# Addressing of the per-partition vector block and placement of the PE warm-up matmuls in a hybrid MoBA and differential attention layer

A Trainium2 kernel in raw Bass, reviewed for correctness before it was run.

## The reference

~~~python
import math
import jax, jax.numpy as jnp
from jax import lax
import numpy as np
D_MODEL = 1024
BATCH = 1
SEQ = 512
DEPTH = 1
HEAD_DIM = 64
MOBA_HEADS = D_MODEL // (2 * HEAD_DIM)
DIFF_HEADS = D_MODEL // (4 * HEAD_DIM)
MOBA_WIDTH = MOBA_HEADS * HEAD_DIM
DIFF_QK_WIDTH = DIFF_HEADS * 2 * HEAD_DIM
DIFF_V_DIM = 2 * HEAD_DIM
DIFF_WIDTH = DIFF_HEADS * DIFF_V_DIM
MIX_WIDTH = MOBA_WIDTH + DIFF_WIDTH
IN_PROJ_WIDTH = 3 * MOBA_WIDTH + 2 * DIFF_QK_WIDTH + DIFF_WIDTH
MOBA_BLOCK = 256
MOBA_TOPK = 3
MOBA_QCHUNK = 32
DENSE_QBLOCK = 128
FFN_HIDDEN = ((8 * D_MODEL + 3 * 256 - 1) // (3 * 256)) * 256
ROPE_THETA = 10000.0
RMS_EPS = 1e-6
kernel_name = "hymba_moba_diffattn_swiglu"
def rms_norm(x, gain):
    xf = x.astype(jnp.float32)
    xf = xf * lax.rsqrt(jnp.mean(xf * xf, axis=-1, keepdims=True) + RMS_EPS)
    return (xf * gain.astype(jnp.float32)).astype(x.dtype)
def rope_tables(seq, dim):
    inv = 1.0 / (ROPE_THETA ** (jnp.arange(0, dim, 2, dtype=jnp.float32) / dim))
    ang = jnp.arange(seq, dtype=jnp.float32)[:, None] * inv[None, :]
    ang = jnp.concatenate([ang, ang], axis=-1)
    return jnp.cos(ang), jnp.sin(ang)
def apply_rope(x, cos, sin):
    half = x.shape[-1] // 2
    rot = jnp.concatenate([-x[..., half:], x[..., :half]], axis=-1)
    return (x.astype(jnp.float32) * cos + rot.astype(jnp.float32) * sin).astype(x.dtype)
def moba_attention(q, k, v):
    B, H, S, D = q.shape
    s_pad = -(-S // MOBA_BLOCK) * MOBA_BLOCK
    pad = ((0, 0), (0, 0), (0, s_pad - S), (0, 0))
    q, k, v = jnp.pad(q, pad), jnp.pad(k, pad), jnp.pad(v, pad)
    nb = s_pad // MOBA_BLOCK
    top_k = min(MOBA_TOPK, nb)
    scale = D ** -0.5
    kb = k.reshape(B, H, nb, MOBA_BLOCK, D)
    vb = v.reshape(B, H, nb, MOBA_BLOCK, D)
    k_mean = jnp.mean(kb.astype(jnp.float32), axis=3).astype(k.dtype)
    b_ix = jnp.arange(B)[:, None, None, None]
    h_ix = jnp.arange(H)[None, :, None, None]
    C = MOBA_QCHUNK
    def chunk(c):
        start = c * C
        blk = start // MOBA_BLOCK
        qc = lax.dynamic_slice_in_dim(q, start, C, axis=2)
        gate = jnp.einsum('bhqd,bhnd->bhqn', qc, k_mean).astype(jnp.float32)
        gate = jnp.where(jnp.arange(nb) < blk, gate, -jnp.inf)
        _, sel = lax.top_k(gate, top_k)
        sel_valid = jnp.arange(top_k) < blk
        k_sel = kb[b_ix, h_ix, sel]
        v_sel = vb[b_ix, h_ix, sel]
        s_sel = jnp.einsum('bhqd,bhqrkd->bhqrk', qc, k_sel).astype(jnp.float32) * scale
        s_sel = jnp.where(sel_valid[:, None], s_sel, -jnp.inf)
        s_sel = s_sel.reshape(B, H, C, top_k * MOBA_BLOCK)
        k_own = lax.dynamic_index_in_dim(kb, blk, axis=2, keepdims=False)
        v_own = lax.dynamic_index_in_dim(vb, blk, axis=2, keepdims=False)
        s_own = jnp.einsum('bhqd,bhkd->bhqk', qc, k_own).astype(jnp.float32) * scale
        q_pos = start + jnp.arange(C)
        k_pos = blk * MOBA_BLOCK + jnp.arange(MOBA_BLOCK)
        s_own = jnp.where(k_pos[None, :] <= q_pos[:, None], s_own, -jnp.inf)
        p = jax.nn.softmax(jnp.concatenate([s_sel, s_own], axis=-1), axis=-1)
        p_sel = p[..., :top_k * MOBA_BLOCK].reshape(B, H, C, top_k, MOBA_BLOCK).astype(v.dtype)
        p_own = p[..., top_k * MOBA_BLOCK:].astype(v.dtype)
        return (jnp.einsum('bhqrk,bhqrkd->bhqd', p_sel, v_sel)
                + jnp.einsum('bhqk,bhkd->bhqd', p_own, v_own))
    outs = lax.map(chunk, jnp.arange(s_pad // C))
    out = outs.transpose(1, 2, 0, 3, 4).reshape(B, H, s_pad, D)
    return out[:, :, :S]
def diff_attention(q, k, v, lam):
    B, H, _, S, D = q.shape
    scale = D ** -0.5
    QB = DENSE_QBLOCK
    k_pos = jnp.arange(S)
    def qblock(i):
        start = i * QB
        qb = lax.dynamic_slice_in_dim(q, start, QB, axis=3)
        s = jnp.einsum('bhmqd,bhmkd->bhmqk', qb, k).astype(jnp.float32) * scale
        mask = k_pos[None, :] <= (start + jnp.arange(QB))[:, None]
        p = jax.nn.softmax(jnp.where(mask, s, -jnp.inf), axis=-1)
        a = p[:, :, 0] - lam * p[:, :, 1]
        return jnp.einsum('bhqk,bhkd->bhqd', a.astype(v.dtype), v)
    outs = lax.map(qblock, jnp.arange(S // QB))
    return outs.transpose(1, 2, 0, 3, 4).reshape(B, H, S, v.shape[-1])
def setup_inputs(seed: int = 0) -> dict:
    key = jax.random.key(seed)
    ks = jax.random.split(key, 17)
    f32 = jnp.float32
    def nrm(k, shape, scale):
        return jax.random.normal(k, shape, f32) * scale
    def gain(k, shape):
        return 1.0 + 0.02 * jax.random.normal(k, shape, f32)
    L = DEPTH
    return {
        "x": jax.random.normal(ks[0], (BATCH, SEQ, D_MODEL), f32),
        "attn_norm": gain(ks[1], (L, D_MODEL)),
        "w_in": nrm(ks[2], (L, D_MODEL, IN_PROJ_WIDTH), D_MODEL ** -0.5),
        "moba_q_norm": gain(ks[3], (L, HEAD_DIM)),
        "moba_k_norm": gain(ks[4], (L, HEAD_DIM)),
        "diff_q_norm": gain(ks[5], (L, HEAD_DIM)),
        "diff_k_norm": gain(ks[6], (L, HEAD_DIM)),
        "lambda_q1": nrm(ks[7], (L, HEAD_DIM), 0.1),
        "lambda_k1": nrm(ks[8], (L, HEAD_DIM), 0.1),
        "lambda_q2": nrm(ks[9], (L, HEAD_DIM), 0.1),
        "lambda_k2": nrm(ks[10], (L, HEAD_DIM), 0.1),
        "diff_subln": gain(ks[11], (L, DIFF_V_DIM)),
        "w_out": nrm(ks[12], (L, MIX_WIDTH, D_MODEL), MIX_WIDTH ** -0.5),
        "ffn_norm": gain(ks[13], (L, D_MODEL)),
        "w_gate": nrm(ks[14], (L, D_MODEL, FFN_HIDDEN), D_MODEL ** -0.5),
        "w_up": nrm(ks[15], (L, D_MODEL, FFN_HIDDEN), D_MODEL ** -0.5),
        "w_down": nrm(ks[16], (L, FFN_HIDDEN, D_MODEL), FFN_HIDDEN ** -0.5),
    }
def reference(x, attn_norm, w_in, moba_q_norm, moba_k_norm, diff_q_norm, diff_k_norm,
              lambda_q1, lambda_k1, lambda_q2, lambda_k2, diff_subln, w_out,
              ffn_norm, w_gate, w_up, w_down):
    B, S, _ = x.shape
    cos, sin = rope_tables(S, HEAD_DIM)
    splits = [MOBA_WIDTH, 2 * MOBA_WIDTH, 3 * MOBA_WIDTH,
              3 * MOBA_WIDTH + DIFF_QK_WIDTH, 3 * MOBA_WIDTH + 2 * DIFF_QK_WIDTH]
    for l in range(DEPTH):
        lambda_init = 0.8 - 0.6 * math.exp(-0.3 * l)
        h = rms_norm(x, attn_norm[l])
        proj = jnp.einsum('bsd,de->bse', h, w_in[l])
        mq, mk, mv, dq, dk, dv = jnp.split(proj, splits, axis=-1)
        mq = rms_norm(mq.reshape(B, S, MOBA_HEADS, HEAD_DIM), moba_q_norm[l]).transpose(0, 2, 1, 3)
        mk = rms_norm(mk.reshape(B, S, MOBA_HEADS, HEAD_DIM), moba_k_norm[l]).transpose(0, 2, 1, 3)
        mv = mv.reshape(B, S, MOBA_HEADS, HEAD_DIM).transpose(0, 2, 1, 3)
        mq, mk = apply_rope(mq, cos, sin), apply_rope(mk, cos, sin)
        moba_out = moba_attention(mq, mk, mv)
        moba_out = moba_out.transpose(0, 2, 1, 3).reshape(B, S, MOBA_WIDTH)
        dq = rms_norm(dq.reshape(B, S, DIFF_HEADS, 2, HEAD_DIM), diff_q_norm[l]).transpose(0, 2, 3, 1, 4)
        dk = rms_norm(dk.reshape(B, S, DIFF_HEADS, 2, HEAD_DIM), diff_k_norm[l]).transpose(0, 2, 3, 1, 4)
        dv = dv.reshape(B, S, DIFF_HEADS, DIFF_V_DIM).transpose(0, 2, 1, 3)
        dq, dk = apply_rope(dq, cos, sin), apply_rope(dk, cos, sin)
        lam = (jnp.exp(jnp.sum(lambda_q1[l].astype(jnp.float32) * lambda_k1[l].astype(jnp.float32)))
               - jnp.exp(jnp.sum(lambda_q2[l].astype(jnp.float32) * lambda_k2[l].astype(jnp.float32)))
               + lambda_init)
        diff_out = diff_attention(dq, dk, dv, lam)
        diff_out = rms_norm(diff_out, diff_subln[l]) * (1.0 - lambda_init)
        diff_out = diff_out.transpose(0, 2, 1, 3).reshape(B, S, DIFF_WIDTH)
        mixed = jnp.concatenate([moba_out, diff_out], axis=-1)
        x = x + jnp.einsum('bse,ed->bsd', mixed, w_out[l])
        h = rms_norm(x, ffn_norm[l])
        g = jnp.einsum('bsd,df->bsf', h, w_gate[l])
        u = jnp.einsum('bsd,df->bsf', h, w_up[l])
        x = x + jnp.einsum('bsf,fd->bsd', jax.nn.silu(g) * u, w_down[l])
    return x
_drawn_inputs = setup_inputs
def setup_inputs(seed=0):
    import zlib
    import numpy as np
    out = dict(_drawn_inputs(seed))
    spreads = {}
    factors = {'attn_norm': 2.757,
     'moba_q_norm': 8.0,
     'moba_k_norm': 8.0,
     'diff_q_norm': 4.857,
     'diff_k_norm': 4.754,
     'lambda_k1': 2.926,
     'lambda_q2': 7.528,
     'lambda_k2': 8.0,
     'diff_subln': 4.741,
     'ffn_norm': 4.152}
    for name, (base, spread) in spreads.items():
        noise = np.random.default_rng([zlib.crc32(name.encode()), seed]).standard_normal(out[name].shape)
        drawn = base * np.exp(spread * noise) if base else spread * noise
        out[name] = __import__('jax').numpy.asarray(drawn.astype(out[name].dtype))
    for name, factor in factors.items():
        out[name] = (out[name] * factor).astype(out[name].dtype)
    return out
~~~

## The kernel before

This version read memory that it had not written, or went out of bounds:

~~~text
RuntimeError: Attempt to read data for sbuf tensor small_57 (id: 14) accessed memory that's potentially conflicting with
  - vectors_and_x_by_dim_65 (line 88, 
~~~

Parts that the change does not touch are left out, as marked.

~~~python
from contextlib import ExitStack
import concourse.bass as bass
from concourse import mybir
ALU = mybir.AluOpType
ACT = mybir.ActivationFunctionType
AX = mybir.AxisListType
F32 = mybir.dt.float32
F32R = mybir.dt.float32r
U32 = mybir.dt.uint32
P = 128
SEQ = 512
D = 1024
FFN = 2816
HEAD = 64
EPS = 1e-6
BLOCK = 256
TT = SEQ // P
KT = D // P
PAIRS = 8
MOBA_PAIRS = 4
FT = FFN // P
LAMBDA_INIT = 0.8 - 0.6 * 1.0
Q_GAIN, K_GAIN = KT, KT + PAIRS
RSQRT_OPS = 9
CUBIC = 3.0 / 8.0
RSQRT_MAGIC = 0x5F3759DF
MASKED = -(2.0 ** 127)
WARM = 12
VISITS = ((0, 1), (2,), (3,))
NV = len(VISITS)
FIRST_HALF, SECOND_HALF = slice(0, D // 2), slice(D // 2, D)
NVEC = 32
X_CHUNKS = ((0,), (1,), (2, 3), (4, 5), (6, 7))
def score_at(qt):
    return 2 * P if qt == 0 else 0
OUT_BANKS = ((0, 1, 7, 2), (4, 5, 6, 3))
G_OUT = 3 * PAIRS
G_FFN = G_OUT + KT
G_DOWN = G_FFN + 2 * FT
TILES = G_DOWN + FT
UNITS = FT // 2
HALF = SEQ // 2
KTH = KT // 2
SLOTS = 4
assert FT % 2 == 0
assert SEQ // BLOCK == 2, "MoBA is causal attention for two blocks only"
RING3 = G_OUT + 3
LOADS_BEFORE = (RING3 // 3 + 1, RING3 // 3 + 1, RING3 // 3 + 1, 2)
assert RING3 % 4 == 3
def gate_order():
    order = [(role, 0) for role in ROLES]
    for u in range(1, UNITS):
        order += [("Q1", u)] + [("Q4", u - 1)] * (u > 1) + [("Q2", u)] + [("Q3", u - 1)] * (u > 1)
        order += [("Q6", u), ("Q5", u), ("Q7", u)]
    return order + [("Q4", UNITS - 1), ("Q3", UNITS - 1)]
ROLES = ("B11", "B21", "B12", "B22")
ORDER = gate_order()
PLACE = {q: n for n, q in enumerate(ORDER)}
PRODUCTS = len(ORDER)
AGAIN = SLOTS
FIRST = ((4, 0, 0), (4, 1, 1), (5, 0, 2), (5, 1, 3), (2, 0, 0), (2, 1, 1), (3, 0, 2), (3, 1, 3))
SUM_ORDER = [(u, n) for u in range(1, UNITS) for n in (1, 2, 3, 4)]
SUM_AT = {s: n + 1 for n, s in enumerate(SUM_ORDER)}
def done(n):
    return n + AGAIN + 1
DOWN = ("P1", "P2", "P5", "P6", "P3", "P7", "P4")
CHUNKS = (UNITS + 1) // 2
STEPS = len(DOWN) * CHUNKS
HOMES = {("B11", c): c for c in range(CHUNKS)} | {("B21", c): 6 + c for c in range(CHUNKS)} | {
    ("B22", c): (12, 13, 6, 7, 8, 9)[c] for c in range(CHUNKS)}
SUM_HALF = UNITS // 2 + 1
def step_at(q, c):
    return DOWN.index(q) * CHUNKS + c
def chunk_pairs(c):
    return min(2, UNITS - 2 * c)
def tenant(home, role):
    return 1 + (role == "B22" and home in (6, 7, 8, 9))
def build(nc, x, xt, wt, gain2, lams, ident_in, mask_in, cos_in, sin_in, out):
    with ExitStack() as ctx:
        cursor = [16512]
        def place(name, shape, dt, at=None):
            n = 4
            for s in shape[1:]:
                n *= s
            if at is None:
                at = cursor[0]
                cursor[0] += n
            return nc.alloc_sbuf_tensor_at(name, shape, dt, offset=at), at
        def sem(name):
            return ctx.enter_context(nc.semaphore(name))
        X, _ = place("residual", [P, TT, D], F32)
        RAW, _ = place("w_raw", [P, 4, D], F32)
        WH, at_wh = place("w_hi", [P, 4, D], F32R)
        WL, at_wl = place("w_lo", [P, 4, D], F32R)
        ident, _ = place("ident", [P, P], F32)
        mask, _ = place("mask", [P, P], F32)
        cosT, at_cos = place("cos", [P, SEQ], F32)
        sinT, _ = place("sin", [P, SEQ], F32)
        small, _ = place("small", [P, 256], F32)
        QG, at_tmp = place("q_gained", [P, SEQ], F32)
        QR, _ = place("q_rotated", [P, SEQ], F32)
        QS, _ = place("q_roped", [P, SEQ], F32)
        KG, _ = place("k_gained", [P, SEQ], F32)
        KR, _ = place("k_rotated", [P, SEQ], F32)
        KS, _ = place("k_roped", [P, SEQ], F32)
        VT, _ = place("v_by_dim", [P, SEQ], F32)
        XA, _ = place("vectors_and_x_by_dim", [P, NVEC + 6 * SEQ], F32, at_tmp - 4 * NVEC)
        C1, _ = place("q1_kept", [P, SEQ], F32, at_tmp)
        V3, _ = place("q167_kept", [P, SEQ], F32, at_tmp + 2048)
        V2A, _ = place("q16_kept_0", [P, SEQ], F32, at_tmp + 2 * 2048)
        G0, _ = place("gate_first", [P, SEQ], F32, at_tmp + 3 * 2048)
        T1, _ = place("w_sum_1", [P, D], F32, at_tmp + 4 * 2048)
        U1, _ = place("up_second", [P, SEQ], F32, at_tmp + 6 * 2048)
        WO, _ = place("w_out_parts", [P, 2, D], F32R, at_tmp)
        KB = 1024
        SHIFT = 320
        H1, r0 = place("h_parts", [P, KT, 2, SEQ], F32R)
        MIX, r1 = place("mixed_parts", [P, KT, 2, SEQ], F32R)
        SC, _ = place("h2_sum_parts", [P, 5, 2, KTH, HALF], F32R, r0 + SHIFT)
        LATE = [place(f"down_raw_{n}", [P, D], F32, r0 + (4 * n if n < 5 else 34) * KB)[0] for n in range(6)]
        SN, _ = place("hidden_sums", [P, UNITS, HALF], F32, r0 + 22 * KB)
        RAW1, _ = place("w_raw_odd", [P, 4, D], F32, r0 + 40 * KB + SHIFT)
        G1, _ = place("gate_second", [P, SEQ], F32, r0 + 56 * KB + SHIFT)
        U0, _ = place("up_first", [P, SEQ], F32, r0 + 58 * KB + SHIFT)
        V2B, _ = place("q16_kept_1", [P, SEQ], F32, r0 + 60 * KB + SHIFT)
        HID, _ = place("hidden", [P, FT, SEQ], F32, r0 + 62 * KB + SHIFT)
        A1, _ = place("h2_first_parts", [P, 2, KT, HALF], F32R, r0 + 106 * KB + SHIFT)
        AR, _ = place("hidden_parts", [P, SLOTS, 2, SEQ], F32R, r0 + 106 * KB + 512)
        T2, _ = place("w_sum_2", [P, D], F32, at_cos)
        V2 = (V2A, V2B)
        r2 = r1 + 32 * KB
        VF, _ = place("v_turned", [P, TT, P], F32, r2)
        QF, _ = place("q_ready", [P, SEQ], F32, r2 + 8 * KB)
        KF, _ = place("k_ready", [P, SEQ], F32, r2 + 10 * KB)
        SQQ, _ = place("q_squared", [P, SEQ], F32, r2 + 16 * KB)
        SQK, _ = place("k_squared", [P, SEQ], F32, r2 + 18 * KB)
        MSR, _ = place("mean_square_rows", [P, SEQ], F32, r2 + 2 * KB)
        KBC, _ = place("k_rstd_spread", [P, TT, 2, HEAD], F32, r2 + 20 * KB)
        ON, _ = place("o_normed", [P, TT, P], F32, r2 + 22 * KB)
        LAM0, _ = place("lambda_in", [P, 4 * HEAD], F32, r2 + 22 * KB)
        HN2, _ = place("h2_normed", [P, TT, D], F32, r2)
        JUNK2, _ = place("squares2", [P, D], F32, r2 + 16 * KB)
        G2, _ = place("ffn_gain", [P, D], F32, r2 + 20 * KB)
        r3 = r2 + 24 * KB
        H2R, _ = place("h2_by_dim", [P, KT, SEQ], F32, r3)
        SR, _ = place("h2_sums", [P, 4, KTH, HALF], F32, r2 + 2 * KB + SHIFT)
        PT, _ = place("probsT", [P, 2, TT, SEQ], F32, r3)
        JUNK, _ = place("squares", [P, 2, D], F32, r3 + 16 * KB)
        XB, _ = place("x_by_dim_last", [P, 2 * SEQ], F32, r3)
        ZERO, _ = place("zeros", [P, P], F32, r2)
        PR0, _ = place("probs_0", [P, 2, SEQ], F32, at_wh + 3 * 4 * D)
        PR1, _ = place("probs_1", [P, 2, SEQ], F32, at_wl + 3 * 4 * D)
        PR = (PR0, PR1)
        VEC = small[:, 256 - NVEC:256]
        IND = VEC[:, 26:28]
        NA = small[:, 32:48]
        NY = small[:, 64:80]
        NZ = small[:, 80:96]
        RQ = small[:, 96:104]
        SUM = small[:, 104:112]
        RS = small[:, 112:120]
        MX = small[:, 120:128]
        NB = small[:, 128:136]
        SS = small[:, 136:140]
        SO = small[:, 140:144]
        LP = small[:, 144:148]
        MLAM = small[:, 148:149]
        SUBG = small[:, 149:150]
        NL = small[:, 152:156]
        S2 = small[:, 156:160]
        EX = small[:, 160:176]
        EO = small[:, 176:180]
        XR = small[:, 180:184]
        ps = ctx.enter_context(nc.psum_tensor("ps", [P, 8, SEQ], F32))
        x_in = [sem(f"x_in{t}") for t in range(TT)]
        ident_in_s = sem("ident_in")
        xt_in = [sem(f"x_by_dim_in{c}") for c in range(len(X_CHUNKS))]
        half_in = [sem(f"w_half_in{j}") for j in range(2)]
        half_hi, half_lo = sem("w_half_hi_ready"), sem("w_half_lo_ready")
        zero_s = sem("zeros_ready")
        rope_in = sem("rope_in")
        misc_in = sem("misc_in")
        gain2_in = sem("gain2_in")
        raw_in = [sem(f"raw_in{s}") for s in range(4)]
        raw1_in = [sem(f"raw_odd_in{s}") for s in range(4)]
        sums_w = sem("w_sums_ready")
        c_hi = sem("product_hi_ready")
        c_lo = sem("product_lo_ready")
        c_used = sem("product_done")
        h2r_s = sem("h2_evacuated")
        a1_hi, a1_lo = sem("h2_first_hi_ready"), sem("h2_first_lo_ready")
        a2_hi, a2_lo = sem("h2_second_hi_ready"), sem("h2_second_lo_ready")
        ring_used = sem("out_ring_used")
        sa_s, ss2_s, ss3_s, ss4_s = sem("h2_sum_a"), sem("h2_sum_2"), sem("h2_sum_3"), sem("h2_sum_4")
        sc_hi, sc_lo = sem("h2_sum_hi_ready"), sem("h2_sum_lo_ready")
        c1_s, v2_s, v3_s = sem("q1_kept"), sem("q16_kept"), sem("q167_kept")
        g0_s, u1_s, u0_s = sem("gate_first_sum"), sem("up_second_sum"), sem("up_first_sum")
        sg0_s, sg1_s = sem("silu_first"), sem("silu_second")
        hid_s = sem("hidden_half")
        w_hi = sem("w_hi_ready")
        w_lo = sem("w_lo_ready")
        w_used = sem("w_used")
        x_sq = sem("x_squared")
        x_sq_dve = sem("x_squared_dve")
        x_newton = sem("x_newton_step")
        qk_newton = sem("qk_newton_step")
        o_newton = sem("o_newton_step")
        h2_newton = sem("h2_newton_step")
        ex_ready = sem("eps_scaled")
        xr_s = sem("x_rstd_kept")
        s2_s = sem("residual_squared")
        hn = sem("h2_normed")
        hh = sem("h_hi_ready")
        hl = sem("h_lo_ready")
        lam_dot = sem("lambda_dots")
        lam_exp = sem("lambda_exps")
        lam_step = sem("lambda_step")
        lam_s = sem("lambda_ready")
        q_ev = sem("q_evacuated")
        k_ev = sem("k_evacuated")
        v_ev = sem("v_evacuated")
        q_rot = sem("q_rotated_in")
        k_rot = sem("k_rotated_in")
        q_step = sem("q_rope_step")
        k_step = sem("k_rope_step")
        kn_s = sem("k_normed")
        ms_s = sem("mean_squares")
        msr_s = sem("mean_square_rows")
        msr_ev = sem("mean_square_rows_evacuated")
        rq_s = sem("q_scale_ready")
        kbc_s = sem("k_rstd_spread_ready")
        kb_s = sem("k_rstd_turned")
        v_turn = sem("v_turned")
        vf_s = sem("v_turned_ready")
        sc_s = sem("scores_ready")
        masked = sem("scores_masked")
        mx_s = sem("max_found")
        nb_s = sem("bias_ready")
        ex_s = sem("exp_ready")
        rs_s = sem("sums_inverted")
        lr_s = sem("map1_scale_ready")
        eo_s = sem("o_eps_ready")
        pn_s = sem("probs_normed")
        pt_s = sem("probs_turned")
        pt_ev = sem("probsT_ready")
        pv_s = sem("heads_out")
        o_sq = sem("o_squared")
        on_s = sem("o_normed_ready")
        o_turn = sem("o_turned")
        mh_s, ml_s = sem("mixed_hi_ready"), sem("mixed_lo_ready")
        wo_s = sem("out_rows")
        res = sem("residual_added")
        h2_turned = sem("h2_turned")
        ah_s, al_s = sem("hidden_hi_ready"), sem("hidden_lo_ready")
        late_in = [sem(f"down_raw_in{n}") for n in range(6)]
        tb_added = [sem(f"down_sum_added{c}") for c in range(CHUNKS)]
        t3_added = [sem(f"down_raw_added{c}") for c in range(CHUNKS)]
        s1_s, s2_s_, s3_s, s4_s = (sem(f"hidden_sum_{n}") for n in (1, 2, 3, 4))
        x11a_s, x12a_s, x22a_s = sem("p1_added"), sem("p16_taken"), sem("p5_added")
        x21a_s = sem("p167_added")
        y_done = sem("down_rows")
        y_add = sem("output_added")
        stored = sem("stored")
        def x_by_dim(k):
            return XA[:, NVEC + k * SEQ:NVEC + (k + 1) * SEQ] if k < 6 else XB[:, (k - 6) * SEQ:(k - 5) * SEQ]
        def chunk_of(k):
            return next(c for c, ks in enumerate(X_CHUNKS) if k in ks)
        def from_(t, n):
            return not isinstance(t, int) or t >= n
        def turned(t, qt, a, moba):
            if moba:
                return t * 8 + (2 * qt + a + 1)
            return t * 4 + (4 * MOBA_PAIRS + qt + 1)
        def turned_at(qt, moba):
            return 3 * P if moba and qt == 0 else 0
        def maps(moba):
            return range(2) if moba else range(1)
        def unit_raw(u, role):
            return (RAW, RAW1)[u % 2][:, ROLES.index(role)]
        def unit_raw_wait(engine, u, role):
            n = ROLES.index(role)
            if u % 2:
                engine.wait_ge(raw1_in[n], 16 * (u // 2 + 1))
            else:
                engine.wait_ge(raw_in[n], 16 * (LOADS_BEFORE[n] + u // 2 + 1))
        def down_raw(role, c):
            home = HOMES[role, c]
            where = (RAW1, RAW)[home // 4][:, home % 4] if home < 8 else LATE[home - 8][:]
            return where[:, 0:chunk_pairs(c) * SEQ]
        def down_raw_sem(role, c):
            home = HOMES[role, c]
            return (raw1_in, raw_in)[home // 4][home % 4] if home < 8 else late_in[home - 8]
        def down_raw_wait(engine, role, c):
            home = HOMES[role, c]
            odd = UNITS // 2
            before = 0 if home >= 8 else odd if home < 4 else LOADS_BEFORE[home % 4] + UNITS - odd
            engine.wait_ge(down_raw_sem(role, c), 16 * (before + tenant(home, role)))
        def down_rows(role, c):
            g = G_DOWN + 4 * c + (role in ("B21", "B22"))
            m = (role in ("B12", "B22")) * SEQ
            return wt[g:g + 2 * chunk_pairs(c) - 1:2, :, m:m + SEQ].rearrange("f p n -> p f n")
        def down_source(q, c):
            return down_raw({"P1": "B11", "P5": "B11", "P6": "B11", "P4": "B11", "P2": "B21", "P3": "B22",
                             "P7": "B22"}[q], c)
# ... lines 305 to 332 left out
        def _(sp):
# ... lines 334 to 343 left out
            def load_x(c):
                first, last = X_CHUNKS[c][0], X_CHUNKS[c][-1]
                if c == 0:
                    sp.dma_start(XA[:, 0:NVEC + SEQ], xt[:, 0:NVEC + SEQ]).then_inc(xt_in[c], 16)
                elif last < 6:
                    cs = slice(NVEC + first * SEQ, NVEC + (last + 1) * SEQ)
                    sp.dma_start(XA[:, cs], xt[:, cs]).then_inc(xt_in[c], 16)
                else:
                    sp.dma_start(XB[:], xt[:, NVEC + 6 * SEQ:NVEC + 8 * SEQ]).then_inc(xt_in[c], 16)
            def load_half(j):
                sp.dma_start(RAW[:, j, FIRST_HALF], wt[j, :, FIRST_HALF]).then_inc(half_in[j], 16)
# ... lines 355 to 446 left out
        def _(act):
# ... lines 448 to 479 left out
            def evacuate(p, j, bank, SQ, G, ev, col, evs, o_used):
# ... lines 481 to 486 left out
                if from_(p, 1):
                    act.wait_ge(evs, p * 3)
                nc.scalar.activation(G[:], ps[:, bank], ACT.Copy, scale=VEC[:, bass.ds(p + col, 1)]).then_inc(ev, 1)
            def q_evac(p, o_used):
                evacuate(p, 0, 0, SQQ, QG, q_ev, Q_GAIN, q_step, o_used)
# ... lines 492 to 504 left out
            def exps(t, v, moba):
                act.wait_ge(nb_s, t * NV + (v + 1))
                for qt in VISITS[v]:
                    W = (qt + 1) * P
# ... lines 509 to 548 left out
            def h_hi(k):
                act.wait_ge(xt_in[chunk_of(k)], 16)
                nc.scalar.activation(H1[:, k, 0], x_by_dim(k), ACT.Copy, scale=VEC[:, k:k + 1]).then_inc(hh, 1)
            def early_hi(j, half):
                act.wait_ge(half_in[j] if half == FIRST_HALF else raw_in[j], 16)
# ... lines 554 to 773 left out
        def _(dve):
# ... lines 775 to 886 left out
            def norm(t, v, moba):
# ... lines 888 to 897 left out
                for qt in VISITS[v]:
                    W = (qt + 1) * P
# ... lines 900 to 917 left out
            def mix_lo(t, moba):
# ... lines 919 to 922 left out
                else:
                    nc.vector.scalar_tensor_tensor(out=MIX[:, t, 1], in0=ps[:, 6], scalar=SUBG,
                                                   in1=MIX[:, t, 0].bitcast(F32), op0=ALU.mult,
                                                   op1=ALU.subtract).then_inc(ml_s, 1)
            nc.vector.memset(ZERO[:], 0.0).then_inc(zero_s, 1)
            def h_lo(k):
                dve.wait_ge(hh, k + 1)
                nc.vector.scalar_tensor_tensor(out=H1[:, k, 1], in0=x_by_dim(k), scalar=VEC[:, k:k + 1],
                                               in1=H1[:, k, 0].bitcast(F32), op0=ALU.mult,
                                               op1=ALU.subtract).then_inc(hl, 1)
# ... lines 933 to 967 left out
            for j in range(2):
# ... lines 969 to 972 left out
                nc.vector.tensor_reduce(LP[:, j:j + 1], LAM0[:, 2 * j * HEAD:(2 * j + 1) * HEAD], AX.X,
                                        ALU.add).then_inc(lam_dot, 1)
            nc.vector.tensor_scalar(SUBG, VEC[:, 24:25], 1.0 - LAMBDA_INIT, None, ALU.mult)
            dve.wait_ge(lam_exp, 1)
            step(nc.vector.tensor_tensor(MLAM, LP[:, 3:4], LP[:, 2:3], ALU.subtract), lam_step, 3)
# ... lines 978 to 1265 left out
                    hidden_sum_2(2)
                if s == step_at("P6", 2):
                    hidden_sum_4(1)
                if s == step_at("P6", 3):
                    fold("P5", 1, 1, 4, ALU.add, x22a_s)
                if s == step_at("P6", 5):
                    hidden_sum_4(2)
                if s == step_at("P3", 3):
                    fold("P6", 0, 1, 0, ALU.subtract, x12a_s)
                if s == step_at("P7", 3):
                    dve.wait_ge(x12a_s, 1)
                    fold("P3", 0, 1, 4, ALU.add, y_add)
                if s == step_at("P4", 3):
                    dve.wait_ge(x22a_s, 1)
                    fold("P7", 1, 1, 0, ALU.subtract, y_add)
                    fold("P7", 1, 0, 0, ALU.add, x21a_s)
            dve.wait_ge(x21a_s, 1)
            for t in range(2):
                dve.wait_ge(y_done, t + 1)
                at = (slice(None), 2 + t, slice(0, SEQ))
                nc.vector.tensor_tensor(X[at], ps[:, 6 + t], X[at], ALU.add).then_inc(y_add, 1)
        @block.tensor
        def _(pe):
            def product(dst, lh, ll, rh, rl, start, stop):
                nc.tensor.matmul(dst, lh, rh, start=start, stop=False, skip_group_check=True)
                nc.tensor.matmul(dst, lh, rl, start=False, stop=False, skip_group_check=True)
                return nc.tensor.matmul(dst, ll, rh, start=False, stop=stop, skip_group_check=True)
            def project(p, n):
                j, k = divmod(n, KT)
                early = not from_(p, 1) and j < 2
                if early and k == 0:
                    pe.wait_ge(half_hi, j + 1)
                    pe.wait_ge(half_lo, j + 1)
                if k == (KTH if early else 0):
                    pe.wait_ge(w_hi, p * 3 + (j + 1))
                    pe.wait_ge(w_lo, p * 3 + (j + 1))
                if k == 0:
                    if j == 0 and from_(p, 1):
                        pe.wait_ge(v_ev, p)
                    if j == 1 and from_(p, 1):
                        pe.wait_ge(k_ev, p * 2)
                    if j == 2:
                        pe.wait_ge(q_ev, p * 2 + 2)
                if j == 0 and not from_(p, 1):
                    pe.wait_ge(hh, k + 1)
                    pe.wait_ge(hl, k + 1)
                w = slice(k * P, (k + 1) * P)
                ins = product(ps[:, j % 2], WH[:, j, w], WL[:, j, w], H1[:, k, 0], H1[:, k, 1], k == 0, k == KT - 1)
                if k == KT - 1:
                    ins.then_inc(w_used, 1)
            def mean_square_rows(p):
                pe.wait_ge(k_ev, p * 2 + 1)
                if from_(p, 1):
                    pe.wait_ge(vf_s, p)
                for at, SQ in ((slice(0, 2), SQQ), (slice(HEAD, HEAD + 2), SQK)):
                    ins = nc.tensor.matmul(ps[at, 7], IND, SQ[:], start=True, stop=True, skip_group_check=True)
                ins.then_inc(msr_s, 1)
            def mean_squares(p):
                pe.wait_ge(msr_ev, p + 1)
                rows = HEAD + 2
                for tt in range(TT):
                    ins = nc.tensor.transpose(ps[:, 7, tt * P:tt * P + rows], MSR[0:rows, tt * P:(tt + 1) * P],
                                              ident[0:rows, 0:rows])
                ins.then_inc(ms_s, 1)
            def spread_k(p):
                pe.wait_ge(kbc_s, p + 1)
                for tt in range(TT):
                    ins = nc.tensor.transpose(ps[:, 7, tt * P:(tt + 1) * P],
                                              KBC[:, tt].rearrange("p a e -> p (a e)"), ident[:])
                ins.then_inc(kb_s, 1)
            def turn_v(t):
                pe.wait_ge(v_ev, t + 1)
                pe.wait_ge(kn_s, t + 1)
                for tt in range(TT):
                    ins = nc.tensor.transpose(ps[:, 7, tt * P:(tt + 1) * P], VT[:, tt * P:(tt + 1) * P], ident[:])
                ins.then_inc(v_turn, 1)
            def scores(t, v):
                first = VISITS[v][0]
                if v == 0:
                    pe.wait_ge(q_step, t * 3 + 3)
                    pe.wait_ge(kn_s, t + 1)
                if from_(t, 1) or v >= 1:
                    pe.wait_ge(ex_s, t * 8 + 2 * first)
                rows = (slice(0, HEAD), slice(HEAD, P))
                for qt in VISITS[v]:
                    W = (qt + 1) * P
                    at = score_at(qt)
                    for a in range(2):
                        ins = nc.tensor.matmul(ps[:, 2 + a, at:at + W], QF[rows[a], qt * P:W], KF[rows[a], 0:W],
                                               start=True, stop=True, skip_group_check=True)
                ins.then_inc(sc_s, 1)
            def turn_p(t, qt, moba):
                for a in maps(moba):
                    n = turned(t, qt, a, moba)
                    pe.wait_ge(pn_s, n)
                    if moba and qt == 1:
                        if from_(t, 1):
                            pe.wait_ge(pt_ev, n - 4)
                    elif from_(t, 1) or qt >= 1:
                        pe.wait_ge(pt_ev, n - 2)
                    bank, at = 4 + (a if moba else qt % 2), turned_at(qt, moba)
                    for kt in range(qt + 1):
                        ins = nc.tensor.transpose(ps[:, bank, at + kt * P:at + (kt + 1) * P],
                                                  PR[qt % 2][:, a, kt * P:(kt + 1) * P], ident[:])
                    ins.then_inc(pt_s, 1)
            def heads_out(t, part, moba):
                if part == 0:
                    pe.wait_ge(pt_ev, turned(t, TT - 1, 1 if moba else 0, moba))
                    pe.wait_ge(vf_s, t + 1)
                    if from_(t, 1):
                        pe.wait_ge(ml_s, t)
                if moba:
                    for kt in (2 * part, 2 * part + 1):
                        qs = slice(kt * P, SEQ)
                        for a in range(2):
                            rows = slice(a * HEAD, (a + 1) * HEAD)
                            ins = nc.tensor.matmul(ps[rows, 6, qs], VF[:, kt, rows], PT[:, a, kt, qs], start=kt == 0,
                                                   stop=kt == TT - 1, skip_group_check=True)
                else:
                    for qt in ((0, 1, 2), (3,))[part]:
                        qs = slice(qt * P, (qt + 1) * P)
                        for kt in range(qt + 1):
                            ins = nc.tensor.matmul(ps[:, 6, qs], PT[:, 0, kt, qs], VF[:, kt], start=kt == 0,
                                                   stop=kt == qt, skip_group_check=True)
                if part == 1:
                    ins.then_inc(pv_s, 1)
            def turn_o(t):
                pe.wait_ge(on_s, t - (MOBA_PAIRS - 1))
                for qt in range(TT):
                    ins = nc.tensor.transpose(ps[:, 6, qt * P:(qt + 1) * P], ON[:, qt], ident[:])
                ins.then_inc(o_turn, 1)
            def w_out(half, tt, k):
                cs = slice((k % 2) * SEQ, (k % 2 + 1) * SEQ)
                g = G_OUT + KT // 2 * half + k // 2
                if half == 1:
                    wh, wl = H1[:, k, 0], H1[:, k, 1]
                elif g < RING3:
                    wh, wl = WH[:, k // 2, cs], WL[:, k // 2, cs]
                else:
                    wh, wl = WO[:, 0, cs], WO[:, 1, cs]
                pe.wait_ge(w_lo, g + 1)
                pe.wait_ge(ml_s, k + 1)
                qs = slice(tt * P, (tt + 1) * P)
                ins = product(ps[:, OUT_BANKS[half][tt]], MIX[:, k, 0, qs], MIX[:, k, 1, qs], wh, wl, k == 0, k == KT - 1)
                if (half, tt, k) == (0, TT - 1, KT - 3):
                    ins.then_inc(ring_used, 1)
                if k == KT - 1:
                    ins.then_inc(wo_s, 1)
            pe.wait_ge(zero_s, 1)
            for n in range(WARM):
                nc.tensor.matmul(ps[:, 0, 0:P], ZERO[:], ZERO[:], start=True, stop=True)
            for n in (*range(0, 4), *range(8, 12), *range(4, 8), *range(12, 16)):
                project(0, n)
            pe.wait_ge(hl, KT)
            project(0, 16)
            pe.wait_ge(ident_in_s, 16)
            mean_square_rows(0)
            for n in range(17, 19):
                project(0, n)
            mean_squares(0)
            for n in range(19, 24):
                project(0, n)
            def filler(p):
                done = [0]
                def fill(n):
                    for m in range(done[0], done[0] + n):
                        project(p, m)
                    done[0] += n
                return fill
            def out_filler():
                done = [0]
                def fill(n):
                    for m in range(done[0], done[0] + n):
                        tt, k = (m % 2, m // 2) if m < 12 else (2, m - 12) if m < 18 else (m - 18, 6)
                        if (tt, k) == (0, 0):
                            pe.wait_ge(v_ev, PAIRS)
                            pe.wait_ge(k_ev, 2 * PAIRS)
                        if (tt, k) == (2, 0):
                            pe.wait_ge(vf_s, PAIRS)
                        w_out(0, tt, k)
                    done[0] += n
                return fill
            fill = filler(1)
            spread_k(0)
            fill(2)
            scores(0, 0)
            turn_v(0)
            fill(5)
            scores(0, 1)
            turn_p(0, 0, True)
            turn_p(0, 1, True)
            fill(5)
            scores(0, 2)
            turn_p(0, 2, True)
            fill(5)
            turn_p(0, 3, True)
            mean_square_rows(1)
            fill(3)
            mean_squares(1)
            fill(4)
            spread_k(1)
            heads_out(0, 0, True)
            heads_out(0, 1, True)
            scores(1, 0)
            turn_v(1)
            with pe.Fori(1, MOBA_PAIRS) as t:
                fill = filler(t + 1)
                fill(6)
                scores(t, 1)
                turn_p(t, 0, True)
                turn_p(t, 1, True)
                fill(5)
                scores(t, 2)
                turn_p(t, 2, True)
                fill(6)
                turn_p(t, 3, True)
                mean_square_rows(t + 1)
                fill(3)
                mean_squares(t + 1)
                fill(4)
                spread_k(t + 1)
                heads_out(t, 0, True)
                heads_out(t, 1, True)
                scores(t + 1, 0)
                turn_v(t + 1)
            fill = filler(5)
            fill(6)
            scores(4, 1)
            turn_p(4, 0, False)
            turn_p(4, 1, False)
            fill(5)
            scores(4, 2)
            turn_p(4, 2, False)
            fill(6)
            turn_p(4, 3, False)
            mean_square_rows(5)
            fill(3)
            mean_squares(5)
            fill(4)
            spread_k(5)
            heads_out(4, 0, False)
            heads_out(4, 1, False)
            scores(5, 0)
            turn_v(5)
            with pe.Fori(MOBA_PAIRS + 1, PAIRS - 1) as t:
                fill = filler(t + 1)
                fill(6)
                scores(t, 1)
                turn_p(t, 0, False)
                turn_p(t, 1, False)
                fill(5)
                scores(t, 2)
                turn_p(t, 2, False)
                turn_o(t - 1)
                fill(6)
                turn_p(t, 3, False)
                mean_square_rows(t + 1)
                fill(3)
                mean_squares(t + 1)
                fill(4)
                spread_k(t + 1)
                heads_out(t, 0, False)
                heads_out(t, 1, False)
                scores(t + 1, 0)
                turn_v(t + 1)
            fill = out_filler()
            fill(6)
            scores(7, 1)
            turn_p(7, 0, False)
            turn_p(7, 1, False)
            fill(5)
            scores(7, 2)
            turn_p(7, 2, False)
            turn_o(6)
            fill(6)
            turn_p(7, 3, False)
            fill(4)
            heads_out(7, 0, False)
            heads_out(7, 1, False)
            for k in range(6):
                w_out(0, 3, k)
            for k in range(4):
                w_out(1, 0, k)
            turn_o(PAIRS - 1)
            for k in range(4, 6):
                w_out(1, 0, k)
            w_out(0, 3, 6)
            for tt in range(TT):
                w_out(0, tt, 7)
            def turn_h2(tt):
                pe.wait_ge(hn, tt + 1)
                if tt == 0:
                    pe.wait_ge(res, TT)
                else:
                    pe.wait_ge(h2r_s, tt)
                for k in range(KT):
                    ins = nc.tensor.transpose(ps[:, k // 4, (k % 4) * P:(k % 4 + 1) * P], HN2[:, tt, k * P:(k + 1) * P],
                                              ident[:])
                ins.then_inc(h2_turned, 1)
            for tt in range(TT):
                for k in range(6 if tt == 0 else 0, KT):
# ... lines 1567 to 1646 left out
            TAIL = 2
# ... lines 1648 to 1669 left out
def kernel(**inputs):
# ... lines 1671 to 1692 left out
    for p in range(PAIRS):
        kind = "moba" if p < MOBA_PAIRS else "diff"
        vec[:, 8 + p] = _np.tile(a[kind + "_q_norm"][0], 2)
        vec[:, 16 + p] = _np.tile(a[kind + "_k_norm"][0], 2)
# ... lines 1697 to 1700 left out
    cos = _np.tile(_np.cos(ang), (4, 1)).astype(f32)
    sin = _np.tile(_np.concatenate([-_np.sin(ang), _np.sin(ang)]), (2, 1)).astype(f32)
# ... lines 1703 to 1718 left out
    args = [nc.dram_tensor(n, v.shape, _mybir.dt.from_np(v.dtype), kind="ExternalInput").ap() for n, v in arrays.items()]
    out = nc.dram_tensor("out", (TT, P, D), _mybir.dt.float32, kind="ExternalOutput").ap()
# ... lines 1721 to 1724 left out
~~~

## The change

The small vectors (norm gains, sub-norm gain, indicator columns) arrive in the same DMA as the first block of x by dimension, so the kernel reads them through the tensor which that DMA writes, `XA`. The warm-up matmuls that raise the PE clock move from bank 0 to bank 7 and step over its four 128-column quarters. They then leave zeros in the whole bank that the mean-square rows use first.

~~~diff
--- before.py
+++ after.py
@@ -150,9 +150,9 @@
         ZERO, _ = place("zeros", [P, P], F32, r2)
         PR0, _ = place("probs_0", [P, 2, SEQ], F32, at_wh + 3 * 4 * D)
         PR1, _ = place("probs_1", [P, 2, SEQ], F32, at_wl + 3 * 4 * D)
         PR = (PR0, PR1)
-        VEC = small[:, 256 - NVEC:256]
+        VEC = XA[:, 0:NVEC]
         IND = VEC[:, 26:28]
         NA = small[:, 32:48]
         NY = small[:, 64:80]
         NZ = small[:, 80:96]
@@ -1412,9 +1412,9 @@
                 if k == KT - 1:
                     ins.then_inc(wo_s, 1)
             pe.wait_ge(zero_s, 1)
             for n in range(WARM):
-                nc.tensor.matmul(ps[:, 0, 0:P], ZERO[:], ZERO[:], start=True, stop=True)
+                nc.tensor.matmul(ps[:, 7, n % TT * P:(n % TT + 1) * P], ZERO[:], ZERO[:], start=True, stop=True)
             for n in (*range(0, 4), *range(8, 12), *range(4, 8), *range(12, 16)):
                 project(0, n)
             pe.wait_ge(hl, KT)
             project(0, 16)
~~~

## The check

The check is the build for the chip, then a run in the instruction-level simulator with its race detector on. The run must end, and the outputs must be finite and agree with the reference within bounds. The ways it can end:

A. it passes
B. a data race: two accesses to the same memory (SBUF, PSUM or DRAM) that nothing orders, a PSUM bank conflict among them
C. a semaphore race: a wait that different increments can meet, or an increment or clear that is not ordered with a wait and can change what the wait sees
D. deadlock or hang: instructions wait on each other for ever, whether the build finds the cycle, the simulator stops, or the run times out
E. NaN or inf turns up in an output or on the way
F. wrong values: finite, but they differ from the reference by more than the check allows
G. a read of memory that was never written or still holds another tile's data, or an access out of bounds
H. the build refuses the kernel: no space, an operand or instruction that the hardware rules do not allow, or a check of the builder such as low-precision accumulation
I. the chip stops the program with an error

## The review, before the run

**VEC through XA.** `XA` starts at `at_tmp - 4 * NVEC`, which is 128 bytes before `QG`. `small` is 1024 bytes and ends at `at_tmp`, so the old `small[:, 224:256]` and the new `XA[:, 0:32]` name the same bytes. The old form read them under a tensor that had not written them, which is the reported error. Now writer and reader share one handle: `sp.dma_start(XA[:, 0:NVEC + SEQ], ...)` writes, and `VEC` and `IND` read.

**Later owners of those bytes.** `QG`, `C1` and `WO` start at `at_tmp`, and `T1`, `V3`, `V2A`, `G0` and `U1` lie above it. `T2` covers `cos` and `sin` only (4096 bytes). The highest named column of `small` is `XR` at 180:184. Nothing shown overwrites the 128 bytes, so reads in late pairs still find XA's data. This needs ownership kept by bytes. The layout already depends on that elsewhere, since `PR0` lies on slot 3 of `WH` while slots 0 to 2 stay live.

**Extent.** XA is 128 + 6·2048 = 12416 bytes and ends at `at_tmp + 12288`, exactly where `VT` begins.

**Ordering of VEC.**
- ACT waits on `xt_in[chunk_of(k)]` before `h_hi(0)`.
- DVE follows through `hh`.
- PE reads `IND` after `k_ev`, which ACT raises after that wait.
- The dynamic `VEC[:, bass.ds(p + col, 1)]` stays within columns 8 to 23.

**Reuse of x blocks as QG to KS.** ACT writes `QG` over `x_by_dim(0)`, which DVE reads in `h_lo`. PE waits `hl >= k + 1` for every k of j = 0 before the `w_used` increment at k = 7. An evacuation behind that increment follows all eight `h_lo` reads. The wait inside `evacuate` is not shown.

**Warm-up in bank 7.** `n % TT * P` over 12 trips takes 0, 128, 256, 384 three times, so all 512 columns on 128 partitions become zero. `ZERO` is ready by `pe.wait_ge(zero_s, 1)`. `VF` reuses its bytes only after later PE work.

The placement matters because `mean_square_rows(0)` writes only rows 0:2 and 64:66 of bank 7, while `mean_squares` transposes `MSR[0:66]`. If the hidden evacuation copies 66 rows, it would otherwise read rows 2 to 63, never written, for pair 0. The later `start=True` matmuls do not undo the zeros: the Trainium skill's PSUM page says that flag clears written bits over the bank and quadrant, not data. In later pairs those rows hold finite values from earlier transposes.

**Bank 7 conflicts.** The first non-PE access is likely the hidden MSR evacuation behind `msr_s`, which is attached to a later matmul. The skill's TensorE page states that matmuls complete in program order. For p ≥ 1, `vf_s >= p` guards the bank.

**Bank 0 without warm-up.** Its first matmul is `project(0, 0)` with `start=True`, so it does not depend on the removed zeros. Bank 1 likewise starts at k = 0.

**Counts.** No semaphore changes. The order 0–3, 8–11, 4–7, 12–15 raises `w_used` for j = 0, then j = 1. `LOADS_BEFORE` of 10, 10, 10, 2 matches ring slots 0–2 (9 + 1) and slot 3 (g = 27 and 31).

**Space and shapes.** `AR` ends at 227968, below 229376. The transpose [66, 128] to [128, 66] with a 66×66 identity is consistent.

**Numerics.** The same bytes feed the same operations, and the warm-up products are discarded.

**Least trust.** The earlier version stopped at a `VEC` read, so much of what follows did not run in it. The MSR evacuation and most of the bodies of `evacuate` and `norm` are hidden. A whole-tensor memset of `small`, or an early access to bank 7 by another engine, would break this version. Nothing shown suggests either.

Chances: A 0.64, B 0.08, C 0.03, D 0.03, E 0.06, F 0.06, G 0.08, H 0.01, I 0.01.

Forecast: A

## The result

The version passed the check.

## Why

**The vector block.** The earlier run decides this place. It refused a read through `small_57` because the bytes conflicted with `vectors_and_x_by_dim_65`. `XA` is placed at `at_tmp - 4 * NVEC`, 128 bytes before `at_tmp`. `small` is 1024 bytes long and ends at `at_tmp`, so its columns 224:256 are those same 128 bytes.

The address was therefore right before the change; the handle was not. `load_x(0)` writes through `XA[:, 0:NVEC + SEQ]`, and `VEC = XA[:, 0:NVEC]` now reads through the tensor that wrote. `IND`, the `scale` operands of `evacuate` and `h_hi`, the `scalar` of `h_lo` and the `SUBG` source are all slices of `VEC`, so one line repairs every reader.

**Keeping those bytes in later pairs.** `VEC[:, bass.ds(p + col, 1)]` is read after `QG`, `KG` and the rest have overwritten the upper part of `XA`. No placement shown touches the 128 bytes:
- The owners that start at `at_tmp` (`QG`, `C1`, `WO`) lie above them.
- `T2` is 4096 bytes from `at_cos` and ends where `small` begins.
- The slices of `small` shown end at column 184.

The pass agrees with ownership kept by bytes. A slice of `small` over the columns of `VEC` that are read would have brought the refusal back or damaged a gain.

**Order of the first reads.** ACT waits on `act.wait_ge(xt_in[chunk_of(k)], 16)` before `h_hi(0)` and raises `hh` there. DVE waits on `dve.wait_ge(hh, k + 1)`. PE passes `pe.wait_ge(hh, k + 1)` in `project(0, 0)`, long before `mean_square_rows(0)` reads `IND`. The change moves no wait.

**The warm-up.** `n % TT * P` over 12 trips gives 0, 128, 256 and 384, each three times. The whole of bank 7 is zero on 128 partitions, and no column passes 512. Without the modulo, `n = 4` would start at column 512, outside the bank (not run).

These products need no semaphore against `mean_square_rows(0)`, since both run on PE in program order. Bank 0 loses nothing: `project(0, 0)` opens it with `start` true over all 512 columns.

The zeros have a plausible use. `mean_square_rows(0)` writes only rows 0:2 and 64:66, yet `mean_squares` transposes `MSR[0:rows]` with `rows = HEAD + 2`. If the evacuation copies 66 rows, rows 2:64 of bank 7 need finite contents. For p ≥ 1 the full-height transposes of `spread_k` and `turn_v` have left them.

**Not settled.** The two edits ran only together. The earlier run stopped at the aliased read, so it does not show whether warm-up in bank 0 would have failed. The lines that write `MSR` are left out, so the 66-row copy is an inference. Ordering in the parts left out, such as the waits at the head of `evacuate`, rests on the pass alone.

## On a chip

The Trainium skill's page "PSUM — Partial Sum Buffer" says that PSUM on the chip reads 0.0 in the first kernel of a fresh process and otherwise keeps what earlier kernels in that process left, so the simulator's fill says nothing direct about what rows 2:64 of bank 7 would hold there without the zeros. Nothing shown tells whether twelve warm-up products are enough to raise the PE clock, or how fast the kernel runs.

## The review in hindsight

The forecast was right. The step that decided it was computing that `small[:, 224:256]` and `XA[:, 0:32]` are the same bytes, then listing every later owner near `at_tmp` to show that none covers them. That turned the earlier error from a suspected overwrite into a matter of the handle, and narrowed the risk of late reads of `VEC` to the lines left out.

The second useful step was to ask what the warm-up move was for and to find the rows of bank 7 that `mean_square_rows` leaves unwritten. It was put as a conditional, as the left-out evacuation requires.

One argument was weaker than it needed to be. The order of PE's read of `IND` was hung on `k_ev`, and no printed line raises `k_ev` by name. `pe.wait_ge(hh, k + 1)` in `project` is printed and settles it alone, because `hh` is raised by `h_hi` after the wait on `xt_in`.

## What to carry to other kernels

When two tensors are placed over the same bytes, read through the one whose write put the data there; the run before this change refused the right bytes under the wrong name. After such a change, list every later placement and slice that touches the range, with numbers. When warm-up work moves to another PSUM bank, check both that the old bank opens with `start` and which rows or columns of the new bank a later wide read needs filled.
